# A change to a kernel

A Trainium2 kernel in Tile. Each change is traced through the code before it is run; then its result is given, and at the end why.

## The inputs

From the reference program:

~~~python
D_MODEL = 1024
BATCH = 1
SEQ = 256
DEPTH = 1
GRID_W = 64
CTX_LEN = 256
EPS = 1e-6
S5_WIDTH = D_MODEL
S5_GROUP = 16
S5_GROUPS = S5_WIDTH // S5_GROUP
S5_STATE = 64
S5_DT_MIN = 1e-3
S5_DT_MAX = 1e-1
SSD_WIDTH = 2 * D_MODEL
SSD_HEADDIM = 64
SSD_HEADS = SSD_WIDTH // SSD_HEADDIM
SSD_GROUPS = 8
SSD_HPG = SSD_HEADS // SSD_GROUPS
SSD_STATE = 128
SSD_CONV = 5
SSD_CHUNK = 128
SSD_CONV_DIM = SSD_WIDTH + 2 * SSD_GROUPS * SSD_STATE
SSD_DT_MIN = 1e-3
SSD_DT_MAX = 1e-1
IN_STATE_COLS = S5_WIDTH + SSD_CONV_DIM + 2 * SSD_HEADS
IN_COLS = IN_STATE_COLS + SSD_WIDTH + 2 * D_MODEL
IN_SPLITS = (S5_WIDTH, S5_WIDTH + SSD_CONV_DIM, IN_STATE_COLS, IN_STATE_COLS + SSD_WIDTH, IN_STATE_COLS + SSD_WIDTH + D_MODEL)
N_EXPERTS = 32
TOP_K = 4
D_EXPERT = D_MODEL
SWIGLU_ALPHA = 1.702
SWIGLU_LIMIT = 7.0
MOE_BLOCK = 128
kernel_name = 'hybrid_s5_ssd_moe_dit_block'
~~~

The reference program's inputs, by name, type and shape:

~~~text
x: float32 [1, 256, 1024]
c: float32 [1, 1024]
ctx: float32 [1, 256, 1024]
c_ctx: float32 [1024]
ada_w: float32 [1, 1024, 6144]
ada_b: float32 [1, 6144]
norm_mix_w: float32 [1, 1024]
w_in: float32 [1, 1024, 9280]
s5_lam_re: float32 [1, 2, 64, 64]
s5_lam_im: float32 [1, 2, 64, 64]
s5_log_dt: float32 [1, 2, 64]
s5_b_re: float32 [1, 2, 64, 64, 16]
s5_b_im: float32 [1, 2, 64, 64, 16]
s5_c_re: float32 [1, 2, 64, 16, 64]
s5_c_im: float32 [1, 2, 64, 16, 64]
s5_d: float32 [1, 1024]
s5_glu_w: float32 [1, 1024, 1024]
s5_glu_b: float32 [1, 1024]
ssd_conv_w: float32 [1, 5, 4096]
ssd_conv_b: float32 [1, 4096]
ssd_dt_bias: float32 [1, 2, 32]
ssd_a_log: float32 [1, 2, 32]
ssd_d: float32 [1, 32]
ssd_norm_w: float32 [1, 2048]
w_branch_a: float32 [1, 1024, 1024]
w_branch_b: float32 [1, 2048, 1024]
w_out: float32 [1, 1024, 1024]
norm_ffn_w: float32 [1, 1024]
router_w: float32 [1, 1024, 32]
router_b: float32 [1, 32]
moe_w_gate: float32 [1, 32, 1024, 1024]
moe_b_gate: float32 [1, 32, 1024]
moe_w_up: float32 [1, 32, 1024, 1024]
moe_b_up: float32 [1, 32, 1024]
moe_w_down: float32 [1, 32, 1024, 1024]
moe_b_down: float32 [1, 32, 1024]
final_norm_w: float32 [1024]
~~~

## The kernel

This version passes the check below. Parts that the changes do not touch are left out, as marked.

~~~python
import math
from contextlib import ExitStack
import concourse.bass as bass
import concourse.tile as tile
from concourse import mybir
from concourse.masks import make_identity
F32 = mybir.dt.float32
F32R = mybir.dt.float32r
BF16 = mybir.dt.bfloat16
I32 = mybir.dt.int32
U32 = mybir.dt.uint32
AF = mybir.ActivationFunctionType
ALU = mybir.AluOpType
ET = mybir.EngineType
PSUM = bass.MemoryType.PSUM
DRAM = bass.MemoryType.DRAM
P = 128
D = 1024
KD = D // P
NTOK = 256
EPS = 1e-6
NE = 32
NG = 8
CAP = 64
NBW = 11, 6
NW, NH, NL = 4, 3, 3
LOOK = 2
S5POS = 0, 1, 3, 5
PRIO = dict(gemm=-1, conv=-1, out=0, decay=0, vgen=0, states=0, wgen=0, tables=0, other=-1)
PACE = dict(out=1, decay=1, vgen=1, states=1, wgen=1, tables=1)
NEAR = 100
def bcast(ap, axis, n):
    a = ap.unsqueeze(axis)
    shape = list(a.shape)
    shape[axis] = n
    return a.to_broadcast(shape)
def build(tc, I, out, dbg=None, upto=99):
# ... lines 38 to 42 left out
    const = es.enter_context(tc.tile_pool(name="const", bufs=1))
    dram = es.enter_context(tc.tile_pool(name="dram", bufs=1, space=DRAM))
    ident = const.tile([P, P], F32, name="ident")
    make_identity(nc, ident)
    ones = const.tile([P, P], F32, name="ones")
    pool.memset(ones, 1.0)
    def tri(name, base, cm, step, t=None):
        t = const.tile([P, P], F32, name=name) if t is None else t
        pool.affine_select(out=t, in_=ones, compare_op=ALU.is_ge, fill=0.0, base=base,
                           pattern=[[step, P]], channel_multiplier=cm)
        return t
    triUL = const.tile([P, 2, P], F32, name="triUL")
# ... lines 55 to 58 left out
    epsc = const.tile([P, 1], F32, name="epsc")
    dve.memset(epsc, EPS)
    halfpi = const.tile([P, 1], F32, name="halfpi")
    dve.memset(halfpi, math.pi / 2)
    md = dram.tile([2, 4, 512], F32, name="md")
    def modrow(dst, v):
        act.dma_start(dst, md.rearrange("h j n -> (h j) n")[2 * v:2 * v + 2].rearrange("a n -> (a n)").partition_broadcast(P))
    late = ExitStack()
    L = late.enter_context(tc.tile_pool(name="late", bufs=1))
    W = late.enter_context(tc.tile_pool(name="wstream", bufs=NW))
    H = late.enter_context(tc.tile_pool(name="whi", bufs=NH))
    ps = late.enter_context(tc.tile_pool(name="ps", bufs=1, space=PSUM))
    front = ExitStack()
    F = front.enter_context(tc.tile_pool(name="front", bufs=1, side="right"))
    def mm_ps(name="mm"):
        return ps.tile([P, 512], F32, tag="mm", name=name, bufs=2)
    def aux_ps(name="aux"):
        return ps.tile([P, 512], F32, tag="aux", name=name, bufs=2)
    def s5_ps(name="s5"):
        return ps.tile([P, 512], F32, tag="s5", name=name, bufs=2)
    def y_ps(name="yps"):
        return ps.tile([P, 512], F32, tag=name, name=name, bufs=1)
    cc = F.tile([P, 2, KD], F32, name="cc")
    sp.dma_start(cc, I["ccol"])
    xall = [F.tile([P, D], F32, tag=("R", "et", "rt", "et")[t], name="xall", bufs=1 + t % 2) for t in range(4)]
    for t in range(4):
        act.dma_start(xall[t], (I["xp"], I["ctx"])[t // 2][t % 2 * P:t % 2 * P + P, :])
    s5p = F.tile([P, 3, 64], F32, tag="cv3", name="s5p", bufs=2)
    sp.dma_start(s5p, I["s5p"])
    def param(shape, src, name):
        t = F.tile(shape, F32, name=name)
        pool.dma_start(t, src)
        return t
    adab1 = param([P, 16], I["adab1"], "adab1")
    nmw = param([P, KD], I["nmw"], "nmw")
    wdt = F.tile([P, KD, 64], F32, tag="cv0", name="wdt", bufs=2)
    pool.dma_start(wdt, I["wdt"])
    arow = F.tile([P, 64], F32, tag="cv1", name="arow", bufs=2)
    pool.dma_start(arow, I["alog"].partition_broadcast(P))
    dtb = F.tile([P, 64], F32, tag="cv2", name="dtb", bufs=2)
# ... lines 99 to 105 left out
    s5b = L.tile([P, 2, 64, 16], F32, tag="l8a", name="s5b")
    pool.dma_start(s5b, I["s5b"])
    sil = F.tile([P, 2, KD], F32, name="sil")
    act.activation(sil, cc, AF.Silu)
    scl = F.tile([P, KD, 32], F32, name="scl")
    dve.tensor_copy(scl[:, :, 0:16], bcast(sil[:, 0, :], 2, 16))
    dve.tensor_copy(scl[:, :, 16:32], bcast(sil[:, 1, :], 2, 16))
    ss = F.tile([P, 4], F32, name="ss")
    for t in range(4):
        junk = F.tile([P, D], F32, tag="xw1", name="junk")
        act.activation(junk, xall[t], AF.Square, accum_out=ss[:, t:t + 1])
    rstd = F.tile([P, 4], F32, name="rstd")
# ... lines 118 to 121 left out
    xT = L.tile([P, KD, 512], F32, tag="ybT", name="xT")
# ... lines 123 to 128 left out
    def s5_discretise():
        lr, li, ld = s5p[:, 0, :], s5p[:, 1, :], s5p[:, 2, :]
        n = [0]
        both = F.tile([P, 32, 64], F32, tag="Y", name="s5small")
        E, small = both[:, 0:18].rearrange("p (a k) g -> p a k g", a=2), both[:, 18:32]
        def t():
            n[0] += 1
            return small[:, n[0] - 1, :]
# ... lines 137 to 146 left out
        r8 = F.tile([P, 64], F32, name="r8")
        act.activation(r8, x, AF.Exp, scale=8.0)
        MAGIC = 12582912.0
# ... lines 150 to 164 left out
        mask = F.tile([P, 64], I32, tag="rot", name="s5mask", bufs=2)
# ... lines 166 to 192 left out
        fri = F.tile([P, 2, 64], F32, tag="adab", name="s5f")
# ... lines 194 to 204 left out
        tw = F.tile([P, 4, 64], F32, tag="dg", name="s5tw")
        def cmul(o0, o1, a0, a1, b, nb):
            w = tw[:, :nb, :]
            ar, ai = E[:, 0, a0:a1, :], E[:, 1, a0:a1, :]
            br, bi = bcast(E[:, 0, b, :], 1, nb), bcast(E[:, 1, b, :], 1, nb)
            dve.tensor_mul(w, ai, bi)
            dve.tensor_mul(E[:, 0, o0:o1, :], ar, br)
            dve.tensor_sub(E[:, 0, o0:o1, :], E[:, 0, o0:o1, :], w)
            dve.tensor_mul(w, ai, br)
            dve.tensor_mul(E[:, 1, o0:o1, :], ar, bi)
            dve.tensor_add(E[:, 1, o0:o1, :], E[:, 1, o0:o1, :], w)
# ... lines 216 to 218 left out
        EP = L.tile([P, 2, 9, 64], F32, name="EP")
        pool.tensor_copy(EP[0:64], E[0:64])
        pool.tensor_copy(EP[64:128], E[64:128, :, ::-1, :])
        root = F.tile([P, 2, 64], F32, name="root")
# ... lines 223 to 244 left out
    s5["Bb"] = F.tile([P, 2, 66, 16], F32, name="Bb")
    pool.memset(s5["Bb"][:, :, 64:66, :], 0.0)
    def matvec(pe, dst, wt, c, k):
        for j in range(4):
            pe.matmul(dst[32 * j:32 * j + 32, c * P:(c + 1) * P], scl[:, k], wt[:, j * P:(j + 1) * P], start=(k == 0), stop=(k == KD - 1))
    def ada_tile(n):
        n %= NW + NH + NL
        if n < NW:
            return W.tile([P, 512], F32, tag="w", name="ada")
        return H.tile([P, 512], F32, tag="hl"[n >= NW + NH], name="ada", bufs=NH if n < NW + NH else NL)
    uh = [L.tile([P, 4, 512], F32R, tag=f"uh{i}", name=f"uh{i}") for i in range(2)]
    ul = [L.tile([P, 4, 512], F32R, tag=f"ul{i}", name=f"ul{i}") for i in range(2)]
    modc = F.tile([P, 2, 2, KD], F32, name="modc")
    sc1 = F.tile([P, 2, KD], F32, name="sc1")
    m1, m1t = aux_ps(), aux_ps()
    for c in range(4):
# ... lines 261 to 264 left out
        r1 = F.tile([P, P], F32, tag="us", name="r1")
# ... lines 266 to 268 left out
        dve.tensor_tensor(modc[:, :, :, k2], m1t[:, c * P:(c + 1) * P].rearrange("p (s k w r) -> p w s k r", s=2, k=2, w=2)[:, :, :, :, 0],
                          bcast(adab1.rearrange("p (s k) -> p s k", s=2)[:, :, k2], 1, 2), op=ALU.add)
        dve.scalar_tensor_tensor(sc1[:, :, k2], modc[:, :, 1, k2], 1.0, bcast(nmw[:, k2], 1, 2), op0=ALU.add, op1=ALU.mult)
        for k in (2 * c, 2 * c + 1):
            h_, l_ = uh[k // 4][:, k % 4], ul[k // 4][:, k % 4]
            for wh in range(2):
                o = slice(wh * 256, wh * 256 + 256)
                a, b = sc1[:, wh, k:k + 1], modc[:, wh, 0, k:k + 1]
                act.activation(h_[:, o], xT[:, k, o], AF.Identity, scale=a, bias=b)
                dve.tensor_scalar(xT[:, k, o], xT[:, k, o], a, b, op0=ALU.mult, op1=ALU.add)
            dve.tensor_tensor(l_, xT[:, k], h_.bitcast(F32), op=ALU.subtract)
    def mm3(out, a, b, first, last):
        pe.matmul(out, a[0], b[0], start=first, stop=False)
        pe.matmul(out, a[0], b[1], start=False, stop=False)
        pe.matmul(out, a[1], b[0], start=False, stop=last)
    def split(src, lo):
        w = W.tile([P, 512], F32, tag="w", name="w")
        sp.dma_start(w, src)
        hi = H.tile([P, 512], F32R, tag="h", name="hi")
        act.copy(hi, w)
        low = H.tile([P, 512], F32R, tag="l", name="low", bufs=NL)
        lo.tensor_tensor(low, w, hi.bitcast(F32), op=ALU.subtract)
        return hi, low
    U_dram = [dram.tile([P, 8, 64], F32, name=f"U{ct}") for ct in range(8)]
    def column(src, x, n, lo):
        pt = mm_ps()
        nk = src.shape[1]
        for k in range(nk):
            kk = k % 4
            if kk == 0:
                w = split(src[:, k:k + 4].rearrange("p k c -> p (k c)"), lo)
            mm3(pt[:, 0:n], [a[:, kk * P:(kk + 1) * P] for a in w], x(k), k == 0, k == nk - 1)
        return pt
    def ux(n):
        return lambda k: (uh[k // 4][:, k % 4, 0:n], ul[k // 4][:, k % 4, 0:n])
    id16 = F.tile([P, 16], F32, name="id16")
# ... lines 305 to 307 left out
    def ssd_dt():
        act.activation(arow, arow, AF.Exp)
        wdh = H.tile([P, KD, 64], F32R, tag="h", name="wdh")
        act.copy(wdh, wdt)
        wdl = H.tile([P, KD, 64], F32R, tag="l", name="wdl", bufs=NL)
# ... lines 313 to 316 left out
        dtr = F.tile([64, 512], F32, tag="Ut", name="dtr")
# ... lines 318 to 322 left out
        dtt = F.tile([P, 4, 4, 64], F32, tag="et", name="dtt", bufs=2)
        dtt = [dtt[:, i] for i in range(4)] + [F.tile([P, 4, 64], F32, tag="xtok", name="dtq")]
        def tt():
            n[0] += 1
            return dtt[n[0]]
# ... lines 328 to 340 left out
        dt = F.tile([P, 4, 64], F32, tag="dg", name="dt")
        dve.scalar_tensor_tensor(dt, q, 2.0, x, op0=ALU.mult, op1=ALU.add)
        dtA = F.tile([P, 4, 64], F32, tag="Cn", name="dtA")
# ... lines 344 to 351 left out
        arows = F.tile([64, 256], F32, tag="us", name="arows")
        act.copy(arows, pr[0:64, 0:256])
        acd = dram.tile([64, 256], F32, name="acd")
        act.dma_start(acd, arows)
        lnd = F.tile([P, 2, 64], F32, name="lnd")
        act.activation(lnd, dt[:, 0:2], AF.Ln)
        acs = F.tile([P, 2, 64], F32, name="acs")
# ... lines 359 to 370 left out
        wend = F.tile([P, 8, 32], F32, name="wend")
# ... lines 372 to 375 left out
    ybT = L.tile([P, 16, 256], F32, tag="ybT", name="ybT")
    gate = {}
    def mixers():
        plan = Plan(nc)
        pe, dve, act, pool, sp = plan.pe, plan.dve, plan.act, plan.pool, plan.sp
        tile_, mark, slot = plan.tile, plan.mark, plan.slot
# ... lines 382 to 384 left out
        def add(kind, src, n, *who):
            cols.append((kind, src, n, who))
# ... lines 387 to 398 left out
        def gemm():
            blocks = [(i, k) for i, c in enumerate(cols) for k in range(0, KD, 4)]
            seq, raw, cut = blocks, {}, {}
            def load(b):
                raw[b] = tile_(W, [P, 512], F32, "w", NW)
                i, k = b
                sp.dma_start(raw[b], cols[i][1][:, k:k + 4].rearrange("p k c -> p (k c)"))
            def parts_of(b):
                w = raw.pop(b)
                yield "act", w, slot("h", NH)
                hi = tile_(H, [P, 512], F32R, "h", NH)
                act.copy(hi, w)
                lo = dve if plan.clock["dve"] + 600 < plan.clock["pool"] + 1200 else pool
                yield lo.name, hi, slot("l", NL)
                low = tile_(H, [P, 512], F32R, "l", NL)
                lo.tensor_tensor(low, w, hi.bitcast(F32), op=ALU.subtract)
                cut[b] = hi, low
            for b in seq[:NW]:
                yield "sp",
                load(b)
            for b in seq[:LOOK]:
                yield from parts_of(b)
            for n, b in enumerate(seq):
                if n + LOOK < len(seq):
                    yield from parts_of(seq[n + LOOK])
                i, k = b
                kind, src, w_, who = cols[i]
                if k == 0:
                    if i >= 2:
                        yield "pe", ("free", i - 2)
                    acc[i] = tile_(ps, [P, 512], F32, "mm", 2, True)
                pt = acc[i][:, 0:w_]
                yield "pe", cut[b][0], cut[b][1]
                w = cut.pop(b)
                for kk in range(4):
                    a = [x[:, kk * P:(kk + 1) * P] for x in w]
                    x = ux(w_)(k + kk)
                    pe.matmul(pt, a[0], x[0], start=(k + kk == 0), stop=False)
                    pe.matmul(pt, a[0], x[1], start=False, stop=False)
                    pe.matmul(pt, a[1], x[0], start=False, stop=(k + kk == KD - 1))
                if k:
                    mark(("col", i))
                plan.at("gemm", n / len(seq))
                if n + NW < len(seq):
                    yield "sp", slot("w", NW)
                    load(seq[n + NW])
        def take(*who):
            i = where[who]
            return i, acc[i], ("col", i)
        def modulations():
            sums = tile_(L, [P, 4, 512], F32, "l8a")
            ring = [sums[:, 0:2], tile_(F, [P, 2, 512], F32, "Toe")]
            for n in range(33):
# ... lines 452 to 460 left out
                if n % 16 == 0:
                    m2 = tile_(ps, [P, 512], F32, "y5", 1, True)
                yield "pe", ("loaded", n)
                for kk in range(2):
# ... lines 465 to 477 left out
        def sigmoids():
            for v in range(2):
                n = 4 - 2 * v
                tags = [(F, "et")] * 2 if v == 0 else [(L, "xl")] * 2 + [(L, "mb")] * 2
                for m in range(8):
                    yield "act", ("col", where["gate", v, m]), ("out", NG - 1), AF.Sigmoid
                    if m % n == 0:
                        t_ = tile_(tags[m // n][0], [P, n, 256], F32, tags[m // n][1], 2)
                    i, pt, _ = take("gate", v, m)
                    gate[v, m] = t_[:, m % n]
                    act.activation(gate[v, m], pt[:, 0:256], AF.Sigmoid)
                    mark(("free", i))
        def inputs():
            for ct in range(8):
# ... lines 492 to 501 left out
                mark(("U", ct))
        def outer(dst, a, b, negate, name):
            shape = list(dst.shape[2:])
            t1 = tile_(F, [P] + shape, F32, name, 1)
            ee, cc_ = [bcast(x, 3, shape[2]) for x in a], [bcast(x, 2, shape[1]) for x in b]
            dve.tensor_mul(t1, ee[1], cc_[1])
            yield "dve",
            dve.tensor_mul(dst[:, 0], ee[0], cc_[0])
            yield "dve",
            dve.tensor_sub(dst[:, 0], dst[:, 0], t1)
            yield "dve",
            t2 = tile_(F, [P] + shape, F32, name, 1)
            dve.tensor_mul(t2, ee[1], cc_[0])
            yield "dve",
            dve.tensor_mul(dst[:, 1], ee[0], cc_[1])
            yield "dve",
            if negate:
                dve.scalar_tensor_tensor(dst[:, 1], dst[:, 1], -1.0, t2, op0=ALU.mult, op1=ALU.subtract)
            else:
                dve.tensor_add(dst[:, 1], dst[:, 1], t2)
        Vs, Ss = {}, {}
        ys = []
        def vgen():
            for n in range(16):
                g0 = 4 * n
                plan.at("vgen", n / 16)
                if n:
                    yield "dve", ("turned", n - 1)
                V = tile_(F, [P, 2, 4, 16, 8], F32, "V", 1)
                yield "dve",
                yield from outer(V, [Bb[:, ri, g0:g0 + 4, :] for ri in range(2)],
                                 [EP[:, ri, 7::-1, g0:g0 + 4].rearrange("p t g -> p g t") for ri in range(2)], False, "vtv")
                Vs[n] = V
                mark(("V", n))
        tabs = {}
        def tables():
            for qt in range(4):
# ... lines 539 to 541 left out
                T = tile_(F, [P, 2, 16, 34], F32, "T")
                R = tile_(F, [P, 16, 64], F32, "R")
# ... lines 544 to 566 left out
        def states():
            for qt in range(4):
                yield "dve", ("T", qt)
                T, R = tabs.pop(qt)
                Y = tile_(F, [P, 2, 16, 64], F32, "Y")
                for b in range(4):
# ... lines 573 to 581 left out
                    for gp in range(2):
                        yield "pe", ("V", n), slot("s5", 1)
                        pt = tile_(ps, [P, 512], F32, "s5", 1, True)
                        for gg in range(2):
                            for ri in range(2):
# ... lines 587 to 592 left out
                    yield "pe", vT[1], Ut, slot("s5", 1)
                    pst = tile_(ps, [P, 512], F32, "s5", 1, True)
                    for gg in range(4):
                        for ri in range(2):
                            for h in range(2):
                                pe.matmul(pst[64 * h:64 * h + 64, (gg * 2 + ri) * 64:(gg * 2 + ri + 1) * 64],
                                          vT[gg // 2][:, gg % 2, ri, 64 * h:64 * h + 64],
                                          Ut[:, (g0 + gg) % 8].rearrange("p (s c) -> p s c", s=2)[:, :, ::1 - 2 * h], start=True, stop=True)
                    pv = pst.rearrange("p (g r c) -> p r g c", g=4, r=2)
                    gs = slice(gl, gl + 4)
                    for seg in range(2):
                        cs = slice(32 * seg, 32 * seg + 32)
                        tt = []
                        for i in range(2):
                            yield "dve", pst
                            tt.append(tile_(F, [P, 2, 4, 32], F32, "rot", 2))
                            by = T[:, i, gs, 33:1:-1] if seg == 0 else T[:, i, gs, 1:33]
# ... lines 610 to 619 left out
                S = tile_(L, [P, 2, 16, 32], F32, "l4a")
# ... lines 621 to 633 left out
        def outputs():
            for qt in range(4):
# ... lines 636 to 645 left out
                sd = dram.tile([16, 4, 4, 240], F32, name=f"strip{qt}")
                Wts = {}
                def gen(b):
                    plan.at("wgen", (4 * qt + b) / 16)
                    Wt = Wts[b] = tile_(F, [P, 2, 4, 8, 16], F32, "Wt", 2)
                    yield "dve",
                    yield from outer(Wt, [EP[:, ri, 1:9, 16 * qt:16 * qt + 16].rearrange("p t (j b) -> p b j t", b=4)[:, b]
                                          for ri in range(2)], [Ct[:, b, ri] for ri in range(2)], True, "vtw")
                    yield "pe", Wt
                    pb = tile_(ps, [P, 512], F32, "w5", 1, True)
                    for j in range(4):
                        g = qt * 16 + 4 * j + b
# ... lines 658 to 663 left out
                    yield "pe", slot("w5", 1)
                    pf = tile_(ps, [P, 512], F32, "w5", 1, True)
                    for part in range(2):
                        for j in range(4):
# ... lines 668 to 681 left out
                def apply(b):
                    yield "pe", ("S", qt)
                    for ri in range(2):
                        for j in range(4):
                            pe.matmul(yb[32 * j:32 * j + 32, b * P:(b + 1) * P], Ss[qt][:, ri, 4 * j + b],
                                      Wts[b][:, ri, j].rearrange("p t h -> p (t h)"),
                                      start=(b == 0 and ri == 0), stop=False, skip_group_check=True)
                yield from gen(0)
                yield from gen(1)
                if qt == 0:
                    yield "pe", ("ada", 1)
                    ys.append(tile_(L, [P, 8, 256], F32, "l8a"))
                yb = tile_(ps, [P, 512], F32, "y5", 1, True)
                yield from apply(0)
                yield from gen(2)
# ... lines 697 to 719 left out
                yield "pe", yc
                pt = tile_(ps, [P, 512], F32, "w5", 1, True)
                for t in range(8):
                    for r_ in range(2):
# ... lines 724 to 751 left out
        def gates_z():
            for g in range(NG):
                for i in range(2):
                    yield ("act", ("col", where["ssd", g, 4 + i]), AF.Silu) + ((("out", g - 2),) if g > 1 else ())
                    if i == 0:
                        zt = cv[g, 4] = tile_(F, [P, 2, 256], F32, "zt", 2)
                    c, pt, _ = take("ssd", g, 4 + i)
                    act.activation(zt[:, i, :], pt[:, 0:256], AF.Silu)
                    mark(("free", c))
                mark(("z", g))
# ... lines 762 to 783 left out
        def aux():
            return tile_(ps, [P, 512], F32, "aux", 2, True)
        def ssd():
            for g in range(NG):
                plan.at("out", g / NG)
                h4 = slice(4 * g, 4 * g + 4)
                def scale(dst, src, i):
                    dve.tensor_tensor(dst.rearrange("p a (h c) -> p a h c", h=4), src.rearrange("p a (h c) -> p a h c", h=4),
                                      bcast(wend[:, i:i + 2, h4], 3, 64), op=ALU.mult)
                def tokens(s_):
                    px = aux()
                    for c_ in range(2):
                        for i in range(2):
                            pe.transpose(px[:, c_ * 256 + i * P:c_ * 256 + (i + 1) * P], cv[g, i][:, s_, c_ * P:(c_ + 1) * P], ident)
                    return px.rearrange("p (c x) -> p c x", c=2)
# ... lines 799 to 806 left out
                BT = cv[g, 2]
# ... lines 808 to 814 left out
                CT = cv[g, 3]
# ... lines 816 to 844 left out
                dve.tensor_add(pv[:, :, 1], pv[:, :, 1], pL.rearrange("p (d c) -> p d c", d=2))
                py = tile_(ps, [P, 512], F32, "yps", 1, True)
                for d_ in range(2):
                    yield "dve", ("dec", 2 * g + d_), cbm
# ... lines 849 to 853 left out
                    for m_ in range(2):
                        yield "pe", et, rt, pv
                        for i in range(2):
                            for c_ in range(2):
                                cl = slice(c_ * P, (c_ + 1) * P)
                                for hh in range(2):
# ... lines 860 to 862 left out
                                    else:
                                        lhs, rhs = pv[:, d_, (c_ if d_ == 0 else 1 - c_), 64 * h:64 * h + 64], rt[:, h, cl]
                                    pe.matmul(py[64 * hh:64 * hh + 64, i * 256 + c_ * P:i * 256 + (c_ + 1) * P], lhs, rhs,
                                              start=(d_ == 0 and m_ == 0 and i == 0 and c_ == 0), stop=(d_ == 1 and m_ == 1),
                                              skip_group_check=True)
                    mark(("used", 2 * g + d_))
                yield "dve", py
                yv = tile_(L, [P, 2, 256], F32, "mb", 2)
                for i in range(2):
                    dve.scalar_tensor_tensor(yv[:, i], cv[g, i][:, 0], ssdd[:, 2 * g + i:2 * g + i + 1], py[:, i * 256:(i + 1) * 256],
                                             op0=ALU.mult, op1=ALU.add)
                yield "dve", ("z", g)
# ... lines 875 to 921 left out
    def parts(name, tags, src):
        if len(tags) > 1:
            h_, l_ = (L.tile([P, 8, 256], F32R, tag=tags[i], name=name + "hl"[i]) for i in range(2))
        else:
            both = L.tile([P, 2, 8, 256], F32R, tag=tags[0], name=name)
            h_, l_ = both[:, 0], both[:, 1]
        for i in range(4):
            o = slice(2 * i, 2 * i + 2)
            act.copy(h_[:, o], src[:, o])
            dve.tensor_tensor(l_[:, o], src[:, o], h_[:, o].bitcast(F32), op=ALU.subtract)
        return lambda k: (h_[:, k], l_[:, k])
    yx = parts("y", ("uh0", "uh1"), yT)
    yah = L.tile([P, 8, 256], F32R, tag="ul0", name="yah")
    yal = L.tile([P, 8, 256], F32R, tag="ul1", name="yal")
    for m in range(8):
        pt = column(I["glu"][m], yx, 256, lo_late)
        sg = F.tile([P, 256], F32, tag=("us", "Ut")[m % 2], name="sg")
# ... lines 939 to 942 left out
    mT = L.tile([P, 8, 256], F32, tag="l8a", name="mT")
# ... lines 944 to 949 left out
    keep = es.enter_context(tc.tile_pool(name="keep", bufs=1, side="right", reuse_waits="tile"))
    h2 = keep.tile([P, 2, D], F32, name="h2")
    bst = [keep.tile([96, D], BF16, name=f"bst{i}") for i in range(3)]
    oneh = keep.tile([96, NE], BF16, name="oneh")
    for s_ in range(3):
        dve.tensor_copy(oneh[32 * s_:32 * s_ + 32, :], ident[32 * s_:32 * s_ + 32, 32 * s_:32 * s_ + 32])
    for i in range(3):
        bt = L.tile([96, D], F32, tag="bt", name="mbias")
# ... lines 958 to 966 left out
    BW = es.enter_context(tc.tile_pool(name="moew", bufs=NBW[0], side="right", reuse_waits="tile"))
# ... lines 968 to 975 left out
    gm = L.tile([P, D], F32, tag="l4a", name="gm")
    modrow(gm, 0)
    for h in range(4):
        wt = [split(I["wo"][h][:, 2 * i:2 * i + 2].rearrange("p k c -> p (k c)"), lo_late) for i in range(4)]
        hs = slice(256 * h, 256 * h + 256)
        xlat = L.tile([P, 2, 256], F32, tag="xl", name="xlat", bufs=2)
# ... lines 982 to 992 left out
    M = es.enter_context(tc.tile_pool(name="moe", bufs=1, reuse_waits="tile"))
    experts.more = es.enter_context(tc.tile_pool(name="moew2", bufs=NBW[1], reuse_waits="tile"))
    moe(tc, I, out, dbg, M, BW, ident, ones, triUs, epsc, modrow, h2, oneh, bst, experts)
    es.close()
LOG = None
class Plan:
    SETS = {AF.Silu: 1, AF.Exp: 2, AF.Sqrt: 3, AF.Sigmoid: 4, AF.Gelu_apprx_tanh: 5}
    def __init__(self, nc):
        self.clock = dict.fromkeys(("pe", "dve", "act", "pool", "sp", "dma"), 0.0)
        self.ready, self.used, self.slots, self.psum = {}, {}, {}, set()
        self.last, self.table, self.streams, self.writer, self.pos = 0.0, 0, [], {}, {}
        self.pe, self.dve, self.act, self.pool, self.sp = (
            Planned(self, name, eng) for name, eng in
            (("pe", nc.tensor), ("dve", nc.vector), ("act", nc.scalar), ("pool", nc.gpsimd), ("sp", nc.sync)))
    def tile(self, pool, shape, dt, tag, bufs=1, psum=False):
        t = pool.tile(shape, dt, tag=tag, name=tag, bufs=bufs)
        self.ready[t.name] = self.slot(tag, bufs)
        self.slots.setdefault(tag, []).append(t.name)
        if psum:
            self.psum.add(t.name)
        return t
    def slot(self, tag, bufs):
        of = self.slots.get(tag, [])
        return self.used.get(of[-bufs], 0.0) if len(of) >= bufs else 0.0
    def mark(self, name):
        self.ready[name] = self.last
    def add(self, stream, prio):
        self.streams.append((prio, stream))
# ... lines 1021 to 1036 left out
        live = []
# ... lines 1038 to 1050 left out
    def at(self, name, fraction):
        self.pos[name] = fraction
    def rank(self, e):
        name = e[0]
        return PRIO[name] + PACE.get(name, 0) * (self.pos.get(name, 0) - self.pos.get("gemm", 0))
def key(x):
    return getattr(x, "tensor", x).name
class Planned:
    def __init__(self, plan, name, eng):
        self.plan, self.name, self.eng = plan, name, eng
    def __getattr__(self, op):
        fn, plan, name = getattr(self.eng, op), self.plan, self.name
        def call(*args, **kw):
# ... lines 1064 to 1078 left out
            plan.writer[key(out)] = name if op != "dma_start" else None
            plan.last = end
            r = fn(*args, **kw)
            if LOG is not None: LOG.append((name, start, end, op, key(out), r))
# ... lines 1083 to 1106 left out
def rms_rows(nc, pl, src, epsc, name):
    T = src.shape[1]
    ss = pl.tile([P, T], F32, name=name + "ss")
    for t in range(T):
        junk = pl.tile([P, D], F32, tag="xe", name=name + "junk", bufs=2)
        nc.scalar.activation(junk, src[:, t], AF.Square, accum_out=ss[:, t:t + 1])
    nc.scalar.activation(ss, ss, AF.Sqrt, scale=1.0 / D, bias=epsc)
    nc.vector.reciprocal(ss, ss)
    return ss
class Shared:
    def __init__(self, M, pst):
        self.M, self.pst, self.got = M, pst, {}
    def sb(self, tag, cols, bufs=1, dt=F32):
        if tag not in self.got:
            self.got[tag] = self.M.tile([P, cols], dt, tag=tag, name=tag, bufs=bufs)
        return self.got[tag]
    def ps(self, key, tag, bufs):
        if key not in self.got:
            self.got[key] = self.pst(tag, bufs)
        return self.got[key]
def moe(tc, I, out, dbg, M, BW, ident, ones, triUs, epsc, modrow, h2, oneh, bst, load):
# ... lines 1128 to 1130 left out
    ps = es.enter_context(tc.tile_pool(name="moeps", bufs=1, space=PSUM, reuse_waits="tile"))
    def pst(tag, bufs):
        return ps.tile([P, 512], F32, tag=tag, name="p_" + tag, bufs=bufs)
    nfw = M.tile([P, D], F32, tag="ye", name="nfw", bufs=1)
    act.dma_start(nfw, I["nfw"].partition_broadcast(P))
    wsc = M.tile([P, D], F32, tag="gf", name="wsc", bufs=1)
    modrow(wsc, 2)
    dve.scalar_tensor_tensor(wsc, wsc, 1.0, nfw, op0=ALU.add, op1=ALU.mult)
    shf = M.tile([P, D], F32, tag="ye", name="shf", bufs=1)
    modrow(shf, 1)
    r = rms_rows(nc, M, h2, epsc, "f")
    xf = load.more.tile([P, 2, D], F32, tag="w", name="xf")
    xh = M.tile([P, 2, D], F32R, tag="xh", name="xh")
    xl = M.tile([P, 2, D], F32R, name="xl")
# ... lines 1145 to 1148 left out
    rw = M.tile([P, KD, NE], F32, tag="oST", name="rw")
    act.dma_start(rw, I["rw"])
    rb = M.tile([P, NE], F32, name="rb")
    act.dma_start(rb, I["rb"].partition_broadcast(P))
    xfT = []
    for k in range(0, KD, 2):
        pt = pst("gu", 2)
        for kk in range(2):
            for t in range(2):
                pe.transpose(pt[:, kk * 256 + t * P:kk * 256 + (t + 1) * P], xf[:, t, (k + kk) * P:(k + kk + 1) * P], ident)
        if k % 4 == 0:
            xfT.append(M.tile([P, 4, 256], F32, tag="xe", name="xfT", bufs=2))
        act.copy(xfT[k // 4][:, k % 4:k % 4 + 2].rearrange("p k t -> p (k t)"), pt)
    plT = pst("t", 2)
    for k in range(KD):
        pe.matmul(plT[0:NE, 0:256], rw[:, k], xfT[k // 4][:, k % 4], start=(k == 0), stop=(k == KD - 1))
    lgT = M.tile([NE, 256], F32, tag="oSg", name="lgT")
    act.copy(lgT, plT[0:NE, 0:256])
    pl = pst("t", 2)
    for t in range(2):
        pe.transpose(pl[:, t * NE:(t + 1) * NE], lgT[:, t * P:(t + 1) * P], ident[0:NE, 0:NE])
    lg = M.tile([P, 2, NE], F32, name="lg")
    dve.tensor_tensor(lg, pl[:, 0:2 * NE].rearrange("p (t e) -> p t e", t=2), bcast(rb, 1, 2), op=ALU.add)
    dbg("lg", lg)
    for t in range(2):
        act.copy(xh[:, t], xf[:, t])
        pool.tensor_tensor(xl[:, t], xf[:, t], xh[:, t].bitcast(F32), op=ALU.subtract)
    iot = M.tile([P, NTOK], F32, name="iot")
    pool.iota(iot, pattern=[[1, NTOK]], base=0, channel_multiplier=0, allow_small_or_imprecise_dtypes=True)
    v8 = M.tile([P, 2, 8], F32, name="v8")
    i8 = M.tile([P, 2, 8], U32, name="i8")
    i8f = M.tile([P, 2, 8], F32, name="i8f")
    ge = M.tile([P, 2, 4], F32, name="ge")
    nm = M.tile([P, 2], F32, name="nm")
    sm = M.tile([P, 2], F32, name="sm")
    gate = M.tile([P, 2, NE], F32, name="gate")
    sel = M.tile([P, 2, NE], F32, name="sel")
    for t in range(2):
        dve.max(v8[:, t], lg[:, t])
        dve.max_index(i8[:, t], v8[:, t], lg[:, t])
    dve.tensor_copy(i8f, i8)
    dve.tensor_scalar(nm, v8[:, :, 0], -1.0, None, op0=ALU.mult)
    oh = M.tile([P, 2, 4, NE], F32, tag="oxu", name="oh")
    dve.tensor_tensor(oh, bcast(bcast(iot[:, 0:NE], 1, 4), 1, 2), bcast(i8f[:, :, 0:4], 3, NE), op=ALU.is_equal)
    dve.tensor_add(sel, oh[:, :, 0], oh[:, :, 1])
    dve.tensor_add(gate, oh[:, :, 2], oh[:, :, 3])
    dve.tensor_add(sel, sel, gate)
    for t in range(2):
        act.activation(ge[:, t], v8[:, t, 0:4], AF.Exp, bias=nm[:, t:t + 1], accum_out=sm[:, t:t + 1])
    dve.reciprocal(sm, sm)
    pr = pst("t", 2)
    pe.matmul(pr[:, 0:NE], triUs, sel[:, 0], start=True, stop=True)
    pe.matmul(pr[:, NE:2 * NE], triUs, sel[:, 1], start=True, stop=False)
    pe.matmul(pr[:, NE:2 * NE], ones, sel[:, 0], start=False, stop=True)
    pe.matmul(pr[:, 2 * NE:3 * NE], ones, sel[:, 0], start=True, stop=False)
    pe.matmul(pr[:, 2 * NE:3 * NE], ones, sel[:, 1], start=False, stop=True)
    posm = M.tile([P, 2, NE], F32, name="posm")
    dve.scalar_tensor_tensor(posm.rearrange("p t e -> p (t e)"), pr[:, 0:2 * NE], 1.0, sel.rearrange("p t e -> p (t e)"),
                             op0=ALU.add, op1=ALU.mult)
    dve.tensor_scalar(posm, posm, 1.0, None, op0=ALU.subtract)
    pos3 = M.tile([P, 2, NE // 2, 3], F32, name="pos3")
    pv = posm.rearrange("p t (q j) -> p t q j", j=2)
    dve.tensor_copy(pos3[:, :, :, 0:2], pv)
    dve.tensor_copy(pos3[:, :, :, 2:3], pv[:, :, :, 0:1])
    for t in range(2):
        dve.tensor_scalar(ge[:, t], ge[:, t], sm[:, t:t + 1], None, op0=ALU.mult)
    dve.tensor_tensor(oh, oh, bcast(ge, 3, NE), op=ALU.mult)
    dve.tensor_add(oh[:, :, 0], oh[:, :, 0], oh[:, :, 1])
    dve.tensor_add(oh[:, :, 2], oh[:, :, 2], oh[:, :, 3])
    dve.tensor_add(gate, oh[:, :, 0], oh[:, :, 2])
    cnt = M.tile([1, NE], I32, name="cnt")
    dve.tensor_copy(cnt, pr[0:1, 2 * NE:3 * NE])
    dbg("posm", posm)
    dbg("gate", gate)
    gf = M.tile([P, D], F32, tag="gf", name="gf")
    modrow(gf, 3)
    wts = load.wts
    def gemm(dst, e, i, lhs, c):
        nq = P // c
        n = D // nq
        for q in range(nq):
            pe.matmul(dst[c * q:c * q + c, 0:n], oneh[:, e:e + 1].to_broadcast([96, c]), bst[i][:, n * q:n * q + n],
                      start=True, stop=False)
        for k in range(KD):
            for q in range(nq):
                w, o = wts[e, i, (k * D + n * q) // load.unit], (k * D + n * q) % load.unit
                pe.matmul(dst[c * q:c * q + c, 0:n], lhs(k), w[:, o:o + n], start=False, stop=(k == KD - 1))
    def swiglu(pg, pu, g_, s_, u_):
        dve.tensor_scalar(g_, pg, 7.0, None, op0=ALU.min)
        sg = act.activation(s_, g_, AF.Sigmoid, scale=1.702)
        dve.tensor_scalar(u_, pu, -7.0, 7.0, op0=ALU.max, op1=ALU.min)
        dve.scalar_tensor_tensor(u_, u_, 1.0, g_, op0=ALU.add, op1=ALU.mult)
        return sg, dve.tensor_mul(u_, u_, s_)
    class Pair:
        def __init__(self, e0):
            self.e0 = e0
            S = self.S = M.tile([P, 2, 3, CAP], F32R, tag="S", name="S", bufs=2)
            dve.tensor_tensor(S, bcast(bcast(iot[:, 0:CAP], 1, 3), 1, 2), bcast(pos3[:, :, e0 // 2], 3, CAP), op=ALU.is_equal)
            self.Xe = M.tile([P, KD, P], F32, tag="xe", name="xe", bufs=2)
            for k0 in range(0, KD, 4):
                pt = pst("t", 2)
                for k in range(4):
                    n = 0
                    for t in range(2):
                        for x in (xh, xl):
                            pe.matmul(pt[:, k * P:(k + 1) * P], x[:, t, (k0 + k) * P:(k0 + k + 1) * P],
                                      S[:, t, 0:2].rearrange("p j s -> p (j s)"), start=(n == 0), stop=(n == 3))
                            n += 1
                act.copy(self.Xe[:, k0:k0 + 4].rearrange("p k s -> p (k s)"), pt)
        def slots(self):
            S, e0 = self.S.bitcast(F32), self.e0
            pt = pst("t", 2)
            for o in range(2):
                for t in range(2):
                    pe.transpose(pt[:, (2 * o + t) * P:(2 * o + t + 1) * P], S[:, t, o:o + 2].rearrange("p j s -> p (j s)"), ident)
            self.ST = M.tile([P, 2, 2, P], F32, tag="ST", name="ST", bufs=1)
            act.copy(self.ST.rearrange("p o t c -> p (o t c)"), pt)
            pg = pst("t", 2)
            for o in range(2):
                for t in range(2):
                    pe.matmul(pg[:, 2 * o:2 * o + 2], S[:, t, o:o + 2].rearrange("p j s -> p (j s)"), gate[:, t, e0:e0 + 2],
                              start=(t == 0), stop=(t == 1))
            self.gs = M.tile([P, 2, 2], F32, tag="gs", name="gs", bufs=2)
            dve.tensor_copy(self.gs.rearrange("p o j -> p (o j)"), pg[:, 0:4])
            self.y = M.tile([P, 2, 512], F32, tag="ye", name="ye")
        def inner(self, j):
            e = self.e0 + j
            pg, pu = pst("gu", 2), pst("gu", 2)
            def xe(k):
                return self.Xe[:, k, j * CAP:(j + 1) * CAP]
            gemm(pg, e, 0, xe, CAP)
            gemm(pu, e, 1, xe, CAP)
            g_, s_, u_ = (M.tile([P, 512], F32, tag=n, name=n) for n in ("ag", "as", "au"))
            self.u = u_
            return swiglu(pg, pu, g_, s_, u_)
        def outer(self, j):
            e = self.e0 + j
            u_ = self.u
            pa = pst("t", 2)
            for q in range(4):
                pe.transpose(pa[:, q * P:(q + 1) * P], u_[:, q * P:(q + 1) * P], ident)
            aT = M.tile([P, 4, 2, CAP], F32, tag="aT", name="aT")
            act.copy(aT.rearrange("p a b s -> p (a b s)"), pa)
            if j == 0:
                self.slots()
            py = pst("y", 2)
            for q in range(2):
                pe.matmul(py[64 * q:64 * q + 64], oneh[:, e:e + 1].to_broadcast([96, CAP]), bst[2][:, 512 * (q ^ j):512 * (q ^ j) + 512],
                          start=True, stop=False)
            for k in range(KD):
                for q in range(2):
                    c = k * D + 512 * (q ^ j)
                    pe.matmul(py[64 * q:64 * q + 64], aT[:, k % 4, k // 4], wts[e, 2, c // load.unit][:, c % load.unit:c % load.unit + 512],
                              start=False, stop=(k == KD - 1))
            for nh in range(2):
                rows = slice(64 * (nh ^ j), 64 * (nh ^ j) + 64)
                dve.scalar_tensor_tensor(self.y[rows, nh], py[rows], self.gs[rows, nh, j:j + 1], gf[rows, 512 * nh:512 * nh + 512],
                                         op0=ALU.mult, op1=ALU.mult)
        def scatter(self, t):
            for nh in range(2):
                pc = pst("sc", 2)
                pe.matmul(pc, self.ST[:, nh, t], self.y[:, nh], start=True, stop=True)
                ya = h2[:, t, 512 * nh:512 * nh + 512]
                dve.tensor_add(ya, ya, pc)
    def extra_in(e, base, c, T):
        nq = P // c
        n = D // nq
        nb = n // P
        S = T.sb("oS", 128).rearrange("p (t s) -> p t s", t=2)[:, :, 0:c]
        Sg = T.sb("oSg", 256).rearrange("p (t q s) -> p t q s", t=2, q=nq)
        i_ = iot[:, base:base + c]
        for t in range(2):
            dve.tensor_scalar(S[:, t], i_, posm[:, t, e:e + 1], None, op0=ALU.is_equal)
        for t in range(2):
            dve.tensor_scalar(Sg[:, t], bcast(i_, 1, nq), posm[:, t, e:e + 1], gate[:, t, e:e + 1], op0=ALU.is_equal, op1=ALU.mult)
        pt = T.ps("t0", "t", 2)
        m = 0
        for t in range(2):
            for x in (xh, xl):
                for q in range(nq):
                    pe.matmul(pt[c * q:c * q + c, 0:n], S[:, t], x.bitcast(F32)[:, t, n * q:n * q + n], start=(m == 0), stop=(m == 3))
                m += 1
        xt = T.sb("oaT", 512)[:, 0:n]
        act.copy(xt, pt[:, 0:n])
        pt = T.ps("t1", "t", 2)
        for b in range(nb):
            pe.transpose(pt[:, b * P:(b + 1) * P], xt[:, b * P:(b + 1) * P], ident)
        xu = T.sb("oxu", 512)[:, 0:n]
        act.copy(xu, pt[:, 0:n])
        Xe = xu.rearrange("p (b q s) -> p b q s", b=nb, q=nq)
        pg, pu = T.ps("g", "gu", 2), T.ps("u", "gu", 2)
        gemm(pg, e, 0, lambda k: Xe[:, k % nb, k // nb], c)
        gemm(pu, e, 1, lambda k: Xe[:, k % nb, k // nb], c)
        pt = T.ps("t0", "t", 2)
        for t in range(2):
            pe.transpose(pt[:, t * P:(t + 1) * P], Sg[:, t].rearrange("p q s -> p (q s)"), ident)
        ST = T.sb("oST", 256)
        act.copy(ST, pt[:, 0:256])
        g_, s_ = (T.sb(nm_, 512)[:, 0:n] for nm_ in ("ag", "as"))
        swiglu(pg[:, 0:n], pu[:, 0:n], g_, s_, xu)
    def extra_out(e, c, T, after=()):
        nq = P // c
        n = D // nq
        nb = n // P
        ST, u_ = T.sb("oST", 256), T.sb("oxu", 512)
        pa = T.ps("t1", "t", 2)
        for b in range(nb):
            pe.transpose(pa[:, b * P:(b + 1) * P], u_[:, b * P:(b + 1) * P], ident)
        aT = T.sb("oaT", 512)[:, 0:n]
        first = [act.copy(aT, pa[:, 0:n])]
        aT = aT.rearrange("p (b q s) -> p b q s", b=nb, q=nq)
        py = T.ps("t0", "t", 2)
        gemm(py, e, 2, lambda k: aT[:, k % nb, k // nb], c)
        ys = u_[:, 0:n]
        for q in range(nq):
            o = slice(c * q, c * q + c)
            first.append(dve.tensor_mul(ys[o], py[o, 0:n], gf[o, n * q:n * q + n]))
        for a, b in zip(first, after):
            tc.add_manual_dep(a.ins, b.ins.name, mybir.DependencyInfo(mybir.DependencyClass.NoSync, mybir.DependencyReason.DATA), reason="order")
        per = 512 // n
        banks = [T.ps(*b, 2) for b in (("sc0", "sc"), ("sc1", "sc"), ("t1", "t"), ("t0", "t"))]
        for t0 in range(0, 2, per):
            for t in range(t0, t0 + per):
                for q in range(nq):
                    o = slice(c * q, c * q + c)
                    pe.matmul(banks[t0 * nq + q][:, (t - t0) * n:(t - t0 + 1) * n], ST[o, t * P:(t + 1) * P], ys[o], start=True, stop=True)
            for q in range(nq):
                ya = h2[:, t0:t0 + per, n * q:n * q + n]
                dve.tensor_add(ya, ya, banks[t0 * nq + q].rearrange("p (t n) -> p t n", t=per))
    engs = [ET.PE, ET.Activation, ET.DVE]
    def overflow(e, n, rest, T):
        if not rest:
            return
        base, c = rest[0]
        with tc.If(n > base):
            overflow(e, n, rest[1:], T)
            extra_in(e, base, c, T)
            if base > CAP:
                extra_out(e, c, T)
    pair = Pair(0)
    last = None
    for e in range(NE):
        load.until(e + 1, sum(NBW))
        n = nc.values_load(cnt[0:1, e:e + 1], engines=engs, min_val=0, max_val=NTOK)
        T = Shared(M, pst)
        overflow(e, n, [(CAP, 32), (96, 32), (128, 64), (192, 64)], T)
        after = pair.inner(e % 2)
        with tc.If(n > CAP):
            extra_out(e, 32, T, after)
        if e % 2 == 0 and last:
            for t in range(2):
                last.scatter(t)
        if e % 2 and e + 1 < NE:
            last, pair = pair, Pair(e + 1)
            last.outer(1)
        else:
            pair.outer(e % 2)
    ss = M.tile([P, 2], F32, name="oss")
    act.activation(ss, epsc.to_broadcast([P, 2]), AF.Sqrt)
    fnw = M.tile([P, D], F32, tag="xe", name="fnw", bufs=2)
    act.dma_start(fnw, I["fnw"].partition_broadcast(P))
    for t in range(2):
        pair.scatter(t)
        junk = M.tile([P, D], F32, tag="xe", name="junk", bufs=2)
        act.activation(junk, h2[:, t], AF.Square, accum_out=ss[:, t:t + 1])
        act.activation(ss[:, t:t + 1], ss[:, t:t + 1], AF.Sqrt, scale=1.0 / D, bias=epsc)
        dve.reciprocal(ss[:, t:t + 1], ss[:, t:t + 1])
        dve.scalar_tensor_tensor(h2[:, t], h2[:, t], ss[:, t:t + 1], fnw, op0=ALU.mult, op1=ALU.mult)
        sp.dma_start(out[t * P:(t + 1) * P, :], h2[:, t])
    es.close()
class Loads:
    def __init__(self, nc, I, BW, unit):
        self.nc, self.I, self.BW, self.unit = nc, I, BW, unit
        self.wts, self.n = {}, 0
        self.per = KD * D // unit
        self.order = [(e, i, u) for e in range(NE) for i in range(3) for u in range(self.per)]
    def until(self, e, ahead):
        while self.n < min(3 * self.per * (e - 1) + ahead, len(self.order)):
            e_, i, u = self.order[self.n]
            self.n += 1
            pool = self.BW if (self.n - 1) % sum(NBW) < NBW[0] else self.more
            w = pool.tile([P, self.unit], F32, tag="w", name="mw")
            src = self.I[("mg", "mu", "md")[i]][e_].rearrange("p k n -> p (k n)")
            self.nc.sync.dma_start(w, src[:, u * self.unit:(u + 1) * self.unit])
            self.wts[e_, i, u] = w
def layout(inp):
    import numpy as np
    def c(a):
        return np.ascontiguousarray(a)
    A = {}
    x = np.asarray(inp["x"])[0]
    A["xp"] = c(x.reshape(4, 64, D).transpose(1, 0, 2).reshape(NTOK, D))
    A["ctx"] = c(np.asarray(inp["ctx"])[0])
    cv, ccv = np.asarray(inp["c"])[0], np.asarray(inp["c_ctx"])
    A["ccol"] = c(np.stack([cv.reshape(KD, P).T, ccv.reshape(KD, P).T], axis=1))
    aw = np.asarray(inp["ada_w"])[0].reshape(KD, P, 6 * D)
    A["ada1"] = c(aw[:, :, 0:2048].reshape(KD, P, 2, 4, 2, P).transpose(3, 1, 0, 2, 4, 5).reshape(4, P, KD, 4, P))
    A["ada2"] = c(aw[:, :, 2048:].reshape(KD, P, 2, 4, 4, P).transpose(2, 4, 1, 0, 3, 5))
    ab = np.asarray(inp["ada_b"])[0]
    A["adab1"] = c(ab[:2048].reshape(16, P).T)
    A["adab2"] = c(ab[2048:].reshape(2, 4, 512))
    A["nmw"] = c(np.asarray(inp["norm_mix_w"])[0].reshape(KD, P).T)
    wi = np.asarray(inp["w_in"])[0].reshape(KD, P, -1)
    def tiles(cols):
        return wi[:, :, cols].reshape(KD, P, -1, P).transpose(2, 1, 0, 3)
    t_s5 = tiles(slice(0, 1024))
    A["ws5"] = c(t_s5)
    t_x, t_b, t_c = tiles(slice(1024, 3072)), tiles(slice(3072, 4096)), tiles(slice(4096, 5120))
    A["wdt"] = c(wi[:, :, 5120:5184].transpose(1, 0, 2))
    t_z = tiles(slice(5184, 7232))
    A["wg"] = c(np.stack([np.stack([t_x[2 * g], t_x[2 * g + 1], t_b[g], t_c[g], t_z[2 * g], t_z[2 * g + 1]])
                          for g in range(NG)]))
    A["wgate"] = c(tiles(slice(7232, 9280)).reshape(2, 8, P, KD, P))
    s = {k: np.asarray(inp["s5_" + k])[0] for k in
         ("lam_re", "lam_im", "log_dt", "b_re", "b_im", "c_re", "c_im", "d", "glu_w", "glu_b")}
    def q(a):
        return a.transpose(0, 2, 1).reshape(P, 64)
    A["s5p"] = c(np.stack([q(s["lam_re"]), q(s["lam_im"]), np.repeat(s["log_dt"], 64, axis=0)], axis=1))
    A["s5b"] = c(np.stack([s[k].transpose(0, 2, 1, 3).reshape(P, 64, 16) for k in ("b_re", "b_im")], axis=1))
    A["s5c"] = c(np.stack([s[k].transpose(0, 3, 1, 2).reshape(P, 4, 2, 2, 4, 16) for k in ("c_re", "c_im")], axis=1)
                 .transpose(0, 2, 5, 1, 3, 4, 6).reshape(P, 4, 4, 2, 4, 16))
    d4 = s["d"].reshape(4, 2, 2, 4, 16).transpose(1, 2, 4, 0, 3).reshape(4, 16, 16)
    A["s5d"] = c(np.concatenate([d4, d4], axis=1).reshape(P, 16))
    A["cw"] = c(np.asarray(inp["ssd_conv_w"])[0].T.reshape(32, P, 5).transpose(1, 0, 2))
    A["cb"] = c(np.asarray(inp["ssd_conv_b"])[0].reshape(32, P).T)
    A["dtb"] = c(np.asarray(inp["ssd_dt_bias"])[0].reshape(64))
    A["alog"] = c(np.asarray(inp["ssd_a_log"])[0].reshape(64))
    A["ssdd"] = c(np.repeat(np.asarray(inp["ssd_d"])[0], 64).reshape(16, P).T)
    A["ssdn"] = c(np.asarray(inp["ssd_norm_w"])[0].reshape(16, P).T)
    def wtile(w, nk, cols):
        return c(w.reshape(nk, P, -1, cols).transpose(2, 1, 0, 3))
    A["glu"] = wtile(s["glu_w"], KD, 128)
    A["glub"] = c(s["glu_b"].reshape(KD, P).T)
    A["wa"] = wtile(np.asarray(inp["w_branch_a"])[0], KD, 128)
    A["wb"] = wtile(np.asarray(inp["w_branch_b"])[0], 16, 128)
    A["wo"] = wtile(np.asarray(inp["w_out"])[0], KD, 256)
    A["nfw"] = c(np.asarray(inp["norm_ffn_w"])[0])
    A["fnw"] = c(np.asarray(inp["final_norm_w"]))
    A["rw"] = c(np.asarray(inp["router_w"])[0].reshape(KD, P, NE).transpose(1, 0, 2))
    A["rb"] = c(np.asarray(inp["router_b"])[0])
    for n, k in (("mg", "moe_w_gate"), ("mu", "moe_w_up"), ("md", "moe_w_down")):
        A[n] = c(np.asarray(inp[k])[0].reshape(NE, KD, P, D).transpose(0, 2, 1, 3))
    A["mb"] = c(np.stack([np.asarray(inp[k])[0] for k in ("moe_b_gate", "moe_b_up", "moe_b_down")]))
    return A
def kernel(**inputs):
    import numpy as np
    import concourse.bacc as bacc
    from concourse.bass_utils import run_bass_kernel_spmd
    arrays = {"in_" + k: v for k, v in layout(inputs).items()}
    nc = bacc.Bacc("TRN2", target_bir_lowering=False, num_devices=1)
    I = {k[3:]: nc.dram_tensor(k, v.shape, mybir.dt.from_np(v.dtype), kind="ExternalInput").ap()
         for k, v in arrays.items()}
    out = nc.dram_tensor("out", (NTOK, D), F32, kind="ExternalOutput").ap()
    with tile.TileContext(nc) as tc:
        build(tc, I, out)
    r = run_bass_kernel_spmd(nc, [arrays], core_ids=[0])
    o = r.results[0]["out"]
    return np.ascontiguousarray(o.reshape(64, 4, D).transpose(1, 0, 2)).reshape(1, NTOK, D)
~~~

## The check

Each version is built for the chip and then run in the instruction-level simulator with its race detector on. The run must end, and the outputs must be finite and agree with the reference within bounds. A version can fail by a data race, a semaphore race, a deadlock, NaN or inf, wrong values, a read of memory that it has not written, or a refusal by the build. The simulator fills memory that was never written with NaN and refuses most reads of bytes that still belong to an earlier tile. Tile gives a tile its slot at its first write; tiles of one tag take their slots in the order in which the code first writes them, while other ready work may be reordered; a deadlock over slots is found when the kernel is built.

## Change 1, to the kernel above

~~~diff
--- before.py
+++ after.py
@@ -1346,18 +1346,18 @@
         act.copy(ST, pt[:, 0:256])
         g_, s_ = (T.sb(nm_, 512)[:, 0:n] for nm_ in ("ag", "as"))
         swiglu(pg[:, 0:n], pu[:, 0:n], g_, s_, xu)
-    def extra_out(e, c, T, after=()):
+    def extra_out(e, c, T, Tp, after=()):
         nq = P // c
         n = D // nq
         nb = n // P
         ST, u_ = T.sb("oST", 256), T.sb("oxu", 512)
-        pa = T.ps("t1", "t", 2)
+        pa = Tp.ps("t1", "t", 2)
         for b in range(nb):
             pe.transpose(pa[:, b * P:(b + 1) * P], u_[:, b * P:(b + 1) * P], ident)
         aT = T.sb("oaT", 512)[:, 0:n]
         first = [act.copy(aT, pa[:, 0:n])]
         aT = aT.rearrange("p (b q s) -> p b q s", b=nb, q=nq)
-        py = T.ps("t0", "t", 2)
+        py = Tp.ps("t0", "t", 2)
         gemm(py, e, 2, lambda k: aT[:, k % nb, k // nb], c)
         ys = u_[:, 0:n]
         for q in range(nq):
@@ -1366,7 +1366,7 @@
         for a, b in zip(first, after):
             tc.add_manual_dep(a.ins, b.ins.name, mybir.DependencyInfo(mybir.DependencyClass.NoSync, mybir.DependencyReason.DATA), reason="order")
         per = 512 // n
-        banks = [T.ps(*b, 2) for b in (("sc0", "sc"), ("sc1", "sc"), ("t1", "t"), ("t0", "t"))]
+        banks = [Tp.ps(*b, 2) for b in (("sc0", "sc"), ("sc1", "sc"), ("t1", "t"), ("t0", "t"))]
         for t0 in range(0, 2, per):
             for t in range(t0, t0 + per):
                 for q in range(nq):
@@ -1384,7 +1384,7 @@
             overflow(e, n, rest[1:], T)
             extra_in(e, base, c, T)
             if base > CAP:
-                extra_out(e, c, T)
+                extra_out(e, c, T, T)
     pair = Pair(0)
     last = None
     for e in range(NE):
@@ -1393,16 +1393,15 @@
         T = Shared(M, pst)
         overflow(e, n, [(CAP, 32), (96, 32), (128, 64), (192, 64)], T)
         after = pair.inner(e % 2)
-        with tc.If(n > CAP):
-            extra_out(e, 32, T, after)
+        this = pair
         if e % 2 == 0 and last:
             for t in range(2):
                 last.scatter(t)
         if e % 2 and e + 1 < NE:
             last, pair = pair, Pair(e + 1)
-            last.outer(1)
-        else:
-            pair.outer(e % 2)
+        with tc.If(n > CAP):
+            extra_out(e, 32, T, Shared(M, pst), after)
+        this.outer(e % 2)
     ss = M.tile([P, 2], F32, name="oss")
     act.activation(ss, epsc.to_broadcast([P, 2]), AF.Sqrt)
     fnw = M.tile([P, D], F32, tag="xe", name="fnw", bufs=2)
~~~

### Trace

1. Hunks in the diff's order.
   - `extra_out` gains a parameter `Tp`. `pa`, `py` and the four `banks` now come from `Tp.ps` (PSUM tags "t" and "sc"); `ST`, `u_` and `aT` stay on `T.sb`.
   - `overflow` passes `extra_out(e, c, T, T)`.
   - In the expert loop, `with tc.If(n > CAP)` moves below the `last.scatter` calls and below `Pair(e + 1)`. It gets a fresh `Shared(M, pst)`.
   - `this = pair` is taken before the reassignment, and `this.outer(e % 2)` replaces the two branches.

2. Which pair does `outer` serve? At e=0, `this` is Pair(0) and `outer(0)` runs on it. At e=1, `this` is Pair(0); then `last, pair = pair, Pair(2)`, so `this.outer(1)` equals the old `last.outer(1)`. At e=2, `last` is Pair(0), `this` is Pair(2), and `outer(0)` runs on Pair(2). At e=31, `e + 1 < NE` is false, so `this` is `pair` and `outer(1)` runs. All 32 calls match the old selection.

3. Arguments. With `def extra_out(e, c, T, Tp, after=())`, the overflow call leaves `after` empty. The loop call passes the tuple from `pair.inner`, which returns `swiglu`'s `(sg, mul)`. Both names are bound before use.

4. Does `extra_out` lose data that lived in `T.t1` or `T.t0`? In `extra_in`, `t1` holds the transposes and is emptied by `act.copy(xu, pt[:, 0:n])`. `t0` ends with the Sg transposes and is emptied by `act.copy(ST, pt[:, 0:256])`. `extra_out` first writes `pa` by `pe.transpose` and `py` by a matmul with `start=True`. Nothing is carried over in PSUM, so a new tile there starts from its own writes.

5. Is every byte that is read written? With c=32: nq=4, n=256, nb=2, per=2. `pa[:, 0:256]` gets two 128-column transposes, and the copy reads 0:256. `py` gets four 32-row blocks of 256 columns, and the four `tensor_mul` read `py[o, 0:n]` per block. The output loop runs only t0=0: `banks[0..3]`, each written for t=0 at columns 0:256 and t=1 at 256:512, all 512 columns. The `tensor_add` reads exactly those. The order sc0, sc1, t1, t0 reuses `pa` after its copy and `py` after its multiplies; Tile records both as write-after-read on the same tiles.

6. SBUF tiles now live longer: `T`'s oST and oxu must survive scatter and `Pair(e + 1)`. oaT is rewritten in `extra_out` before it is read. Pair writes tags S, xe and, later, ag, as, au, ST, gs, ye, aT. Scatter writes only "sc" and h2. No tag among oST, oxu, oaT is allocated there; the next owner is the next iteration's `T`, whose first write comes after this If in code. So the held values in oxu (`u_`) and oST arrive intact.

7. Could slot order on "t" (2 banks) deadlock? Code order for odd e: T.t0, T.t1, Pair's two `pt`, Tp.t1, Tp.t0, then the `pa` of `this.outer(1)`. `T`'s two tiles now have their last access inside the overflow If. Pair's first `pt` waits for that release. Each Pair `pt` is freed by its `act.copy`, which needs only xh, xl, S and an Xe slot. Tp's two tiles then need both banks, with nothing else asking in the If. `outer` comes later. For even e there is no Pair, and the chain is shorter.
   In the old order `T` held both "t" banks until the later If was done, so a Pair placed between would have had to wait on it. The fresh `Tp` is exactly what removes that cycle.

8. Tag "sc" (2 banks): at even e with `last`, scatter makes four `pc`, each released by `tensor_add(ya, ya, pc)`. Then Tp.sc0 and sc1 take the two. T.sc0 and T.sc1 exist only for the deeper overflow sections and are last used there. No holder waits for a later instruction.

9. Pair resources at odd e: S has bufs=2. At e=1, Pair(2).S takes the second slot; at e=3, Pair(4).S waits for Pair(0).S, last read in `slots()` at e=0. Xe has bufs=2, and Pair(0).Xe is last read in `inner(1)` at e=1. Neither depends on the moved If.
   ye and ST have one slot: `outer(0)` of e=2 writes them in `slots()`, after `last.scatter` in the same iteration, as before. "au" is read by `this.outer` after the If; `extra_out` works in oxu, not "au". None of these makes the If wait on something behind it.

10. The manual edge: `add_manual_dep(a.ins, b.ins.name, ...)` pairs the extra copy on ScalarE with the Sigmoid, and the first multiply on VectorE with the last multiply of `swiglu`. The Sigmoid and that multiply are in `inner`, ahead of scatter, Pair and the If. Does the move turn the edge into a cycle? If the If follows `inner`, the edge agrees with code order. Read the other way, `inner`'s two instructions would wait for the If, which needs Pair and scatter, and neither reads the current `self.u`. No cycle arises under either reading.

11. Tiles whose accesses all lie inside one If: Tp's t1, t0, sc0, sc1 are such, and T's t0, t1 have become such. The tiles "g" and "u" of `T` already have all their accesses under the overflow If, and `inner` then takes "gu". So the pattern is one that the printed passing loop exercises, taken and not taken alike.

12. Weights: `load.until(e + 1, sum(NBW))` is called only at the top of an iteration. `extra_out` reads `wts[e, 2, ...]` within the same iteration, before the following loads in code. The unit is in an omitted line, but the move stays between the same two `until` calls, so the ordering of weight reads against refills is the same.

13. h2: scatter and `extra_out` both add in place on VectorE, now in the other order. Addition order alters rounding only; Tile tracks both on the h2 tile. gf, gate and oneh are constant here. `this.y` and `this.gs` are untouched by `extra_out`.

14. Register `n` is loaded on PE, Activation and DVE before overflow and used again in the moved If. No reload intervenes, and the body uses only `pe`, `act` and `dve`.

15. Space and operand rules: PSUM tags gu, t, y, sc at two banks each make 8 banks, unchanged. No SBUF tag or size grows. Operands and partition offsets in `extra_out` are the same expressions; the Trainium skill's PSUM page has `first_mm` clear bits over bank × quadrant, and the c=32 blocks sit in four separate quadrants.

16. Weighing: the riskiest new access is `Tp.ps("t1", "t", 2)` after `Pair(e + 1)` has cycled both "t" banks. It is closed by `act.copy(self.Xe[:, k0:k0 + 4]...)`, which frees each bank, and by `T`'s last use in `extra_in`. No fault was found; the forecast is a pass, with residual doubt over slot scheduling around the moved If.

Verdict before the run: it passes the check (chance of passing: 88 in 100).

### Result

The version passed the check.

## Why change 1 passed

A near version deadlocked:

~~~text
DeadlockException: Deadlock detected!
Tile S_12858 (needed by I-12859, InstTensorTensor from kernel.py::1246) is waiting for a slot of tag 'S' (without tag= or offset=, a tile's tag is its name) of pool 'moe' (bufs=2); all of that tag's slots are held by S_10182, S_11520.
Tile p_y_12285 (needed by I-12286, InstMatmult from kernel.py::1296) is waiting for a slot of tag 'y' of pool 'moeps' (bufs=2); all of that tag's slots are held by p_y_10947, p_y_11622.
Tile p_sc_10857 (needed by I-10858, InstMatmult from kernel.py::1310) is waiting for a slot of tag 'sc' of pool 'moeps' (bufs=2); all of that tag's slots are held by p_sc_10443, p_sc_10444.
[cut]
~~~

From that version to this one:

~~~diff
--- before.py
+++ after.py
@@ -1347,10 +1347,10 @@
         g_, s_ = (T.sb(nm_, 512)[:, 0:n] for nm_ in ("ag", "as"))
         swiglu(pg[:, 0:n], pu[:, 0:n], g_, s_, xu)
-    def extra_out(e, c, T, after=()):
+    def extra_out(e, c, T, Tp, after=()):
         nq = P // c
         n = D // nq
         nb = n // P
         ST, u_ = T.sb("oST", 256), T.sb("oxu", 512)
-        pa = T.ps("t1", "t", 2)
+        pa = Tp.ps("t1", "t", 2)
         for b in range(nb):
             pe.transpose(pa[:, b * P:(b + 1) * P], u_[:, b * P:(b + 1) * P], ident)
@@ -1358,5 +1358,5 @@
         first = [act.copy(aT, pa[:, 0:n])]
         aT = aT.rearrange("p (b q s) -> p b q s", b=nb, q=nq)
-        py = T.ps("t0", "t", 2)
+        py = Tp.ps("t0", "t", 2)
         gemm(py, e, 2, lambda k: aT[:, k % nb, k // nb], c)
         ys = u_[:, 0:n]
@@ -1367,5 +1367,5 @@
             tc.add_manual_dep(a.ins, b.ins.name, mybir.DependencyInfo(mybir.DependencyClass.NoSync, mybir.DependencyReason.DATA), reason="order")
         per = 512 // n
-        banks = [T.ps(*b, 2) for b in (("sc0", "sc"), ("sc1", "sc"), ("t1", "t"), ("t0", "t"))]
+        banks = [Tp.ps(*b, 2) for b in (("sc0", "sc"), ("sc1", "sc"), ("t1", "t"), ("t0", "t"))]
         for t0 in range(0, 2, per):
             for t in range(t0, t0 + per):
@@ -1385,5 +1385,5 @@
             extra_in(e, base, c, T)
             if base > CAP:
-                extra_out(e, c, T)
+                extra_out(e, c, T, T)
     pair = Pair(0)
     last = None
@@ -1401,5 +1401,5 @@
             last, pair = pair, Pair(e + 1)
         with tc.If(n > CAP):
-            extra_out(e, 32, T, after)
+            extra_out(e, 32, T, Shared(M, pst), after)
         this.outer(e % 2)
     ss = M.tile([P, 2], F32, name="oss")
~~~

The place most likely to break is tag "sc" (two slots) at an even expert that has a `last`. Where a count can pass 96, `overflow` runs `extra_out(e, c, T, T)`, which first writes `T`'s sc0 and sc1. In the near version the later `extra_out(e, 32, T, after)` took the same two tiles again, so they stayed held until that If. `last.scatter(t)` stands before the If and first needs `pc = pst("sc", 2)`. The If's `dve.tensor_add(ya, ya, ...)` on `h2` must follow scatter's add on the same tile. Each waited for the other.

The message fits: `p_sc_10857`, needed by the matmul I-10858, finds the tag held by `p_sc_10443` and `p_sc_10444`, likely `T`'s pair. The S and y waits are likely consequences; the list is cut.

Here `banks = [Tp.ps(*b, 2) ...]` with `Shared(M, pst)` gives the If its own tiles. `T`'s sc tiles are last used inside `overflow` and released before scatter. In the starting kernel, the If stood before scatter, so the held tiles were freed first. The rule, that a slot frees only after its tile's last access, is Tile's; the message shows only which tiles held the slots. The deadlock yields no program.

On a chip. No chip run of this version is shown, and a pass in the simulator leaves that open.

The trace in hindsight. The forecast was right. Step 8 decided it: "T.sc0 and T.sc1 exist only for the deeper overflow sections and are last used there" is the fact that frees both sc slots before `last.scatter`. Step 7 put its weight on tag "t" and said the fresh `Tp` "is exactly what removes that cycle". The printed part of the message names S, y and sc, not t, so a t cycle is not shown. `T`-based code would also first-write no new "t" tile in the moved If, so the wait is real but the cycle unproven. Step 10 left the direction of the manual edge open; the pass settles that the build accepts it. Step 12 did not rest on the left-out `unit`. Step 7 is also wrong that at even e "the chain is shorter": `outer(0)` calls `slots()`, which takes two more "t" tiles in place of Pair's two, so both chains have seven. Step 9 is wrong that ye is written in `slots()`: it is only requested there, and its first write is the `scalar_tensor_tensor` at the end of `outer`, still after `last.scatter`. Neither slip changes the verdict.

To carry over. When a block that reuses cached tiles is moved below code that asks for the same tags, check for each tag whether the cached tiles are held across that code and whether the moved block depends on it, here through `h2`.
